# A change to a kernel

A Trainium2 kernel in raw Bass. Each change is traced through the code before it is run; then its result is given, and at the end why.

## The inputs

From the reference program:

~~~python
D_MODEL = 1024
BATCH = 1
SEQ = 512
DEPTH = 1
NSA_HEADS = 8
NSA_GROUPS = 2
HEADS_PER_GROUP = NSA_HEADS // NSA_GROUPS
HEAD_DIM = 64
NSA_WIDTH = NSA_HEADS * HEAD_DIM
KV_WIDTH = NSA_GROUPS * HEAD_DIM
CMP_BLOCK = 32
CMP_STRIDE = 16
CMP_HIDDEN = 256
SEL_BLOCK = 64
SEL_TOPK = 16
WINDOW = 512
Q_BLOCK = 64
ROPE_THETA = 10000.0
FORCED_SCORE = 1.0e4
NEG = -1.0e30
S5_WIDTH = D_MODEL // 2
S5_GROUP = 16
S5_GROUPS = S5_WIDTH // S5_GROUP
S5_STATE = 64
DT_MIN = 1.0e-3
DT_MAX = 1.0e-1
N_BRANCHES = 2
RMS_EPS = 1.0e-6
D_IN = NSA_WIDTH + 6 * KV_WIDTH + 3 * NSA_HEADS + NSA_WIDTH + 2 * S5_WIDTH + N_BRANCHES * D_MODEL
kernel_name = "hybrid_nsa_s5_gated_block"
~~~

The reference program's inputs, by name, type and shape:

~~~text
x: float32 [1, 512, 1024]
norm_g: float32 [1, 1024]
w_in: float32 [1, 1024, 4888]
cmp_pos_k: float32 [1, 32, 64]
cmp_pos_v: float32 [1, 32, 64]
cmp_w1_k: float32 [1, 2048, 256]
cmp_w2_k: float32 [1, 256, 64]
cmp_w1_v: float32 [1, 2048, 256]
cmp_w2_v: float32 [1, 256, 64]
s5_lam_re: float32 [1, 32, 64]
s5_lam_im: float32 [1, 32, 64]
s5_log_dt: float32 [1, 32]
s5_b_re: float32 [1, 32, 64, 16]
s5_b_im: float32 [1, 32, 64, 16]
s5_c_re: float32 [1, 32, 16, 64]
s5_c_im: float32 [1, 32, 16, 64]
s5_d: float32 [1, 512]
w_glu: float32 [1, 512, 512]
b_glu: float32 [1, 512]
w_proj_nsa: float32 [1, 512, 1024]
w_proj_s5: float32 [1, 512, 1024]
w_out: float32 [1, 1024, 1024]
final_g: float32 [1024]
~~~

## The kernel

This version passes the check below. Parts that the changes do not touch are left out, as marked.

~~~python
from contextlib import ExitStack
import concourse.bass as bass
from concourse import mybir
F32 = mybir.dt.float32
F32R = mybir.dt.float32r
ALU = mybir.AluOpType
ACT = mybir.ActivationFunctionType
AX_X = mybir.AxisListType.X
P = 128
T, D = 512, 1024
NT = T // P
KT = D // P
HEADS, GROUPS, DH = 8, 2, 64
HPG = HEADS // GROUPS
NC = 32
S5W = 512
SG, SC, SN = 32, 16, 64
CH = 4
NCH = T // CH
RUN, NRUN = 8, NCH // 8
RUN2 = 4
GP = SG // 2
# ... lines 23 to 30 left out
VAL_N = 2 * P + 3 * HEADS
NRAW, NSPLIT = 3, 2
# ... lines 33 to 42 stand in the diff
        b += [(f"pa{dp}", 1), (f"mga{2 * dp}", 1), (f"mga{2 * dp + 1}", 1)]
    b += [(f"wo{q}_{h}", 1) for q in range(4) for h in range(2)]
# ... lines 45 to 53 left out
def width(tiles):
    return sum(P * (i + 1) for i in tiles)
# ... lines 56 to 62 stand in the diff
    at = {}
    for job, (s0, s1) in FILL.items():
        n = 4 if job[:3] == "glu" else KT
        cuts = [n * k // (s1 - s0 + 1) for k in range(s1 - s0 + 2)]
# ... lines 67 to 73 stand in the diff
    uses, reads, jobs = [0] * 8, [0] * 8, {}
    def use(job, bank, nreads=1, nfills=1):
        before = reads[bank]
        uses[bank] += nfills
        reads[bank] += nreads
        jobs[job] = (bank, before, uses[bank], reads[bank])
    ring = [0]
    def pj(job, nreads=1, banks=tuple(range(8))):
        use(job, banks[ring[0] % len(banks)], nreads)
        ring[0] += 1
    for kt in range(KT):
        use(f"xT{kt}", kt)
# ... lines 86 to 123 stand in the diff
    for s in range(NS + LAG + 1):
        w = s - LAG
# ... lines 126 to 133 left out
        for job in FILL:
# ... lines 135 to 146 left out
def build_program(nc, a, out):
# ... lines 148 to 159 left out
    J = bank_plan()
    ctx = ExitStack()
    with ctx:
        def sb(name, shape, dt=F32):
# ... lines 164 to 182 left out
        qr = sb("qr", [P, HPG, T])
        m = shared("room_q", 2048, [("qn", [P, HPG, T], F32)], [("tmp", [P, 4, T], F32)])
        qn, tmp = m["qn"], m["tmp"]
        sg_nsa = tmp[:, 2:4, :]
        m = shared("room_k", 1024, [("bb", [P, 2, GP, SC], F32)], [("kr", [P, 2, T], F32)], [("gfin", [P, D], F32)])
        bb, kr, gfin = m["bb"], m["kr"], m["gfin"]
# ... lines 189 to 191 left out
        m = shared("room_flat", 2048,
                   [("flat_k", [P, 16, GROUPS, NC], F32), ("flat_v", [P, 16, GROUPS, NC], F32)],
                   [("peT", [P, GROUPS, NT, P], F32), ("e_cmp", [P, NT, HEADS, NC], F32)])
# ... lines 195 to 204 stand in the diff
                   [("prob", [P, 4, GROUPS, T], F32)],
                   [("m_hi", [P, KT, T], F32R)])
        b_rows, E, WT, prob, m_hi = m["b_rows"], (m["E_re"], m["E_nim"]), m["WT"], m["prob"], m["m_hi"]
        m = shared("room_3", 2 * GP * (RUN + 1) * NRUN,
                   [("X", [P, 2, GP, RUN + 1, NRUN], F32)],
                   [("z_hi", [P, 4, T], F32R), ("z_lo", [P, 4, T], F32R)],
                   [("m_lo", [P, KT, T], F32R)])
# ... lines 212 to 222 stand in the diff
        q_swap, sg_s5 = m["q_swap"], m["sg_s5"]
        m = shared("room_5", 640, [("KR", [P, GP, SC], F32), ("shift", [P, CH - 1, P], F32)],
                   [("hidn", [GROUPS * NC, 2, 256], F32)])
        KR, shift, hidn = m["KR"], m["shift"], m["hidn"]
        m = shared("room_6", 512, [("CS", [P, SG, SC], F32)], [("v_blk", [P, GROUPS, HPG * DH], F32)])
        CS, v_blk = m["CS"], m["v_blk"]
        causal = sb("causal", [P, T])
        ident = sb("ident", [P, P])
        CT = sb("CT", [P, 2, GP, SC])
# ... lines 232 to 234 left out
        d_col, bias_glu = pcol[:, 80:84], pcol[:, 84:88]
        powers_sb = sb("powers", [P, 2 * (CH + RUN + RUN2) * GP])
# ... lines 237 to 249 left out
        half_bias = sb("half_bias", [P, 4])
        rms = sb("rms", [P, 6, NT])
        ssq4 = sb("ssq4", [P, NT, 4])
        bank = [ctx.enter_context(nc.psum_tensor(f"bank{i}", [P, 512], F32)) for i in range(8)]
        sx_a, sx_b = bank[5], bank[6]
        table_at = {}
        for n, count in (("pw", CH), ("pq", RUN), ("ps", RUN2)):
# ... lines 257 to 261 left out
        pw_sb, pq_sb, ps_sb = (power_table(powers_sb, n) for n in ("pw", "pq", "ps"))
        pw, pq, ps = (power_table(bank[7], n) for n in ("pw", "pq", "ps"))
        sin_ps = bank[7]
        def sem(name):
            return ctx.enter_context(nc.semaphore(name))
        filled = [sem(f"bank{i}_filled") for i in range(8)]
        drained = [sem(f"bank{i}_drained") for i in range(8)]
        x_in = [sem(f"x{i}_in") for i in range(NT)]
        ident_in, consts_in, rows_in, dt_row_in, dt_spread, b_in, c_in, cmp_in, x_again, gfin_in, g_in_loaded = (sem(n) for n in (
            "ident_in", "consts_in", "rows_in", "dt_row_in", "dt_spread", "b_in", "c_in", "cmp_in", "x_again", "gfin_in", "g_in_loaded"))
        raw_full = [sem(f"raw{i}_full") for i in range(NRAW)]
        hi_done, lo_done, part_used = (sem(n) for n in ("w_hi_done", "w_lo_done", "w_part_used"))
        xs3_done = sem("x3_scaled")
        ssq_done, var_done, sqrt_done, xs_done, hhi_done = (sem(n) for n in (
            "ssq_done", "variance_done", "sqrt_done", "x_scaled", "hT_hi_done"))
        dve, act = sem("dve_chain"), sem("act_chain")
        s5_dt, s5_arg, s5_act, bb_built, w_first, w_built, e_built = (sem(n) for n in (
            "s5_dt", "s5_arguments", "s5_functions", "bb_built", "W_first_lag", "W_built", "E_built"))
# ... lines 280 to 286 stand in the diff
            "cmp_shifted", "cmp_exp", "cmp_masked", "exp_done", "prob_done", "pv_done"))
        bias_done, th_done, f_split, oT_split, m_split, r_done, fin_sq, fin_var, fin_sqrt, rg_done, root_done, stored = (sem(n) for n in (
            "half_bias_done", "tanh_done", "f_split", "oT_split", "merged_split", "residual_done", "final_squares", "final_variance",
            "final_sqrt", "times_gain", "final_root", "stored"))
        y_ready = [sem(f"out{i}_ready") for i in range(NT)]
        zhi_done, fhi_done = sem("z_hi_done"), sem("f_hi_done")
# ... lines 293 to 298 left out
        def bk(job):
            return bank[J[job][0]]
        def open_bank(eng, job):
            b, before, _, _ = J[job]
            if before:
                eng.wait_ge(drained[b], before)
        def fill(ins, job):
            ins.then_inc(filled[J[job][0]], 1)
        def wait_fill(eng, job):
            b, _, fills, _ = J[job]
# ... lines 309 to 317 stand in the diff
        def last_job(name):
            base = name.rstrip("0123456789")
# ... lines 320 to 339 left out
        raw_count, count = {}, [0] * NRAW
        for k, (n, _) in enumerate(blocks):
# ... lines 342 to 374 left out
        def _(sp):
            for i in range(NT):
                sp.dma_start(x_sb[:, i, :], a["x"][0, P * i:P * i + P, :]).then_inc(x_in[i], 16)
            def u_to_scratch():
                for t in range(4):
                    wait_drained(sp, f"u{t}")
# ... lines 381 to 389 stand in the diff
                        row = SN * par + SC * e
                        sp.dma_start(U_sh[row:row + SC], by_pos[par, CH - 1 - e]).then_inc(u_in, 16)
            def y_through_scratch():
                for m in range(8):
                    wait_drained(sp, f"Y{m}")
                by_pos = y_scr.rearrange("(q r c) s k -> r s c q k", r=2, c=SC)
                for par in range(2):
                    for j in range(CH):
                        for h in range(2):
                            row = SN * (par if h == 0 else 1 - par) + SC * j
                            gps = slice(GP // 2 * h, GP // 2 * h + GP // 2)
# ... lines 401 to 411 stand in the diff
                sp.dma_start(dt_in[0:GP, :], a["s5_log_dt"][0].rearrange("(q r) -> q r", r=2)).then_inc(dt_row_in, 16)
                for r, n in enumerate(("s5_lam_re", "s5_lam_im")):
                    sp.dma_start(par_rows[0:GP, r, :], a[n][0].rearrange("(q r) p -> q (r p)", r=2)).then_inc(rows_in, 16)
                for r, n in enumerate(("cmp_pos_k", "cmp_pos_v")):
                    sp.dma_start(par_rows[0:GP, 3 + r, :], a[n][0].rearrange("(k j) d -> k (j d)", j=2)).then_inc(rows_in, 16)
# ... lines 417 to 429 left out
            for k, (name, split) in enumerate(blocks):
# ... lines 431 to 445 left out
                elif name[:2] == "gn" or name[0] == "q":
                    c = COL[name[:-1]] + DH * int(name[-1])
                    w = a["w_in"][0].rearrange("(kt p) n -> p kt n", p=P)
                    for g in range(GROUPS):
                        sp.dma_start(dst[:, :, DH * g:DH * g + DH],
                                     w[:, :, c + HPG * DH * g:c + HPG * DH * g + DH]).then_inc(full, 16)
                elif name[:2] == "pa":
                    c = 256 * int(name[2])
                    for g in range(GROUPS):
                        w = a["w_proj_nsa"][0, HPG * DH * g:HPG * DH * g + HPG * DH, c:c + 256]
# ... lines 456 to 472 stand in the diff
                    sp.dma_start(r_sb[:, :, :], a["x"][0].rearrange("(i p) d -> p i d", p=P)).then_inc(x_again, 16)
                    sp.dma_start(gfin[:, :], a["final_g"].partition_broadcast(P)).then_inc(gfin_in, 16)
            for i in range(NT):
                sp.wait_ge(y_ready[i], 1)
                sp.dma_start(out[0, P * i:P * i + P, :], r_sb[:, i, :]).then_inc(stored, 16)
            sp.wait_ge(stored, 16 * NT)
# ... lines 479 to 512 left out
        def _(ac):
# ... lines 514 to 523 left out
            def after(name):
                if split_at[name] + NSPLIT < len(split_names):
                    split_hi(split_at[name] + NSPLIT)
            def evacuate(job, dst, src, func=ACT.Copy, **kw):
                wait_fill(ac, job)
                drain(nc.scalar.activation(dst, src, func, **kw), job)
# ... lines 530 to 563 left out
            ac.wait_ge(bb_built, 2)
            for ri in range(2):
# ... lines 566 to 590 stand in the diff
                if ri == 0:
                    evacuate(f"S{m}", into, src)
# ... lines 593 to 598 stand in the diff
                evacuate(f"V{i}", gate[:, i].rearrange("p h b -> p (h b)"), bk(f"V{i}")[:, 2 * P:VAL_N], ACT.Tanh, scale=0.5)
            after("val1")
            after("val2")
            ac.wait_ge(kr_done, 2)
# ... lines 603 to 626 stand in the diff
            def tanh_free(user):
                if tanh_user[0]:
                    wait_drained(ac, tanh_user[0])
                tanh_user[0] = user
            def fill_part(job):
                kind, t = job[:-1], int(job[-1])
                wait_fill(ac, job)
                tanh_free(job)
                bias = half_bias[:, t:t + 1] if kind == "glu" else 0.0
                nc.scalar.activation(tmp[:, 0, :], bk(job)[:, :], ACT.Tanh, scale=0.5, bias=bias).then_inc(th_done, 1)
                if kind != "glu":
                    after(job)
                elif t % 2:
                    after(f"glu{t // 2}")
            def copy_probs(w):
                n = width(steps[w][2])
                if w >= 2:
# ... lines 644 to 649 stand in the diff
                    copy_probs(w)
                if s < NS:
                    for g in range(GROUPS):
                        wait_drained(ac, f"S{g}_{s}")
                        for k, (i, c) in enumerate(tile_offsets(steps[s][2])):
                            pi = prob[:, s % 4, g, c:c + P * (i + 1)]
# ... lines 656 to 700 left out
        def _(pe):
# ... lines 702 to 711 left out
            def channel_major(job, name, wait_hT=False, kts=(0, KT)):
                w = weights(name)
                if kts[0] == 0:
                    open_bank(pe, job)
                for kt in range(*kts):
                    if wait_hT:
                        wait_drained(pe, f"xT{kt}")
                    ins = mm3(bk(job)[:, :], [v[:, kt, :] for v in w], hT(kt), kt == 0, kt == KT - 1)
                if kts[1] == KT:
                    fill(ins, job)
# ... lines 722 to 729 left out
            def four_transposes(job, sources):
                open_bank(pe, job)
                for n, src in enumerate(sources):
                    ins = nc.tensor.transpose(bk(job)[:, P * n:P * n + P], src, ident[:, :])
                fill(ins, job)
# ... lines 735 to 751 left out
            channel_major("u0", "u0", wait_hT=True)
            pe.wait_ge(b_in, 16 * 2)
            open_bank(pe, "B")
            for r in range(2):
# ... lines 756 to 775 stand in the diff
                ins = nc.tensor.matmul(bk("KR")[SN * par:SN * par + SN, SC * gp:SC * gp + SC],
# ... lines 777 to 782 stand in the diff
            for k in range(2):
                open_bank(pe, f"TT{k}")
                for jj in range(2):
                    j = 2 * k + jj
                    down = shift[:, j, :] if j < CH - 1 else ident[:, :]
                    ins = nc.tensor.matmul(bk(f"TT{k}")[:, 256 * jj:256 * jj + 256], down,
                                           KR[:, :, :].rearrange("p g c -> p (g c)"), start=True, stop=True,
# ... lines 790 to 812 stand in the diff
                for i in range(NT):
                    if n == 0:
                        open_bank(pe, f"V{i}")
                    for kt in range(k0, k1):
                        ins = mm3(bk(f"V{i}")[:, 0:VAL_N], hT(kt, slice(P * i, P * i + P)), [v[:, kt - k0, :] for v in w],
                                  kt == 0, kt == KT - 1)
                    if n == 2:
                        fill(ins, f"V{i}")
                if n < 2:
                    ins.then_inc(part_used, 1)
            def compress(i):
                pair = (("k", flat_k), ("v", flat_v))
                if i == 0:
                    pe.wait_ge(flat_zero, 2)
                    wait_drained(pe, "kc")
                    wait_drained(pe, "vc")
                    open_bank(pe, "H")
                w1 = {}
                for n, _ in pair:
                    k = block_at[f"w1{n}{i}"]
                    pe.wait_ge(raw_full[k % NRAW], raw_count[f"w1{n}{i}"])
                    w1[n] = view(raw, k % NRAW, (4, 256))
                for kk in range(4):
                    for r, (n, flat) in enumerate(pair):
                        ins = nc.tensor.matmul(bk("H")[SN * r:SN * r + SN, 0:256], flat[:, 4 * i + kk].rearrange("p g n -> p (g n)"),
                                               w1[n][:, kk, :], start=(i == 0 and kk == 0), stop=(i == 3 and kk == 3),
                                               skip_group_check=True)
                        if kk == 3 and i < 3:
# ... lines 841 to 852 stand in the diff
                for half in range(2):
# ... lines 854 to 860 stand in the diff
            for half in range(2):
                for g in range(GROUPS):
                    ins = nc.tensor.matmul(bk("KCMP")[DH * g:DH * g + DH, 0:NC], w2[:, 0, half, :],
                                           hid[:, 0, half, NC * g:NC * g + NC], start=(half == 0), stop=(half == 1),
                                           skip_group_check=True)
            fill(ins, "KCMP")
            open_bank(pe, "VCMP")
            for g in range(GROUPS):
                for r in range(HPG):
                    for half in range(2):
                        ins = nc.tensor.matmul(bk("VCMP")[NC * r:NC * r + NC, DH * g:DH * g + DH],
# ... lines 872 to 878 stand in the diff
            for m in range(2):
# ... lines 880 to 892 left out
            for n in range(4):
                for h in range(2):
                    open_bank(pe, f"Y{2 * n + h}")
                for k in range(2):
# ... lines 897 to 905 left out
                    for ri in range(2):
                        for h, par, gp, rows, dst in quads:
                            ins = nc.tensor.matmul(dst, E[ri][rows, gp].rearrange("p j c -> p (j c)"),
                                                   X[rows, ri, gp, 0:RUN, :].rearrange("p j m -> p (j m)"), start=False, stop=(ri == 1),
# ... lines 910 to 915 stand in the diff
                                            for i in range(NT)])
            wait_drained(pe, "VCMP")
# ... lines 918 to 1021 left out
        def _(ve):
            V = nc.vector
            chain = [0]
            def link(ins):
                chain[0] += 1
                ins.then_inc(dve, 1)
                ve.wait_ge(dve, chain[0])
            def tt(o, x, y, op):
                link(V.tensor_tensor(o, x, y, op))
# ... lines 1031 to 1034 left out
            MUL, ADD, SUB = ALU.mult, ALU.add, ALU.subtract
# ... lines 1036 to 1067 left out
            ts(N, N, MAGIC, None, SUB)
            stt(ARG, N, -PI_A, ARG, MUL, ADD)
# ... lines 1070 to 1083 stand in the diff
            tt(ARE, MAG, T1, MUL)
            tt(AIM, MAG, SIN, MUL)
# ... lines 1086 to 1103 left out
            for o, (z0, z1), op in ((bb[:, 0], (ZRE, ZIM), SUB), (bb[:, 1], (ZIM, ZRE), ADD)):
                drain(V.tensor_tensor(ta, b_re, per_channel(z0), MUL), "B")
                ins = V.tensor_tensor(tb, b_im, per_channel(z1), MUL)
                drain(ins, "B")
# ... lines 1108 to 1113 stand in the diff
                n = 1
                while n < count:
                    t0, t1 = pwt[:, 0, 0:n], pwt[:, 1, 0:n]
                    fr, fi = (dst[:, r, n - 1].unsqueeze(1).broadcast_to((P, n, GP)) for r in range(2))
                    tt(t0, dst[:, 0, 0:n], fr, MUL)
                    tt(t1, dst[:, 1, 0:n], fi, MUL)
                    tt(dst[:, 0, n:2 * n], t0, t1, SUB)
                    tt(t0, dst[:, 0, 0:n], fi, MUL)
                    tt(t1, dst[:, 1, 0:n], fr, MUL)
                    tt(dst[:, 1, n:2 * n], t0, t1, ADD)
# ... lines 1124 to 1133 stand in the diff
                link(V.tensor_tensor(pb, pi, xr if cross else xi, MUL))
                return pa, pb
# ... lines 1136 to 1173 stand in the diff
                    for g in range(GROUPS):
                        src = bk(job)[DH * g:DH * g + DH, :].rearrange("p (n k j) -> p j k n", k=8, j=2)
                        for kh in range(2):
                            ins = V.tensor_tensor(flat[to, 8 * kh:8 * kh + 8, g, 0:NC - 1], src[:, jp, :, kh:kh + NC - 1],
# ... lines 1178 to 1185 stand in the diff
                return v.unsqueeze(1).unsqueeze(3).broadcast_to((P, 2, GP, width))
            def step(dst, src, power, width):
# ... lines 1188 to 1194 left out
            def carry_in(dst, src, power, shape, done=None):
# ... lines 1196 to 1198 left out
                for r, (s0, s1), op in ((0, (src[0], src[1]), SUB), (1, (src[1], src[0]), ADD)):
# ... lines 1200 to 1202 left out
                    last = V.tensor_tensor(dst[r], dst[r], tb, op)
                    if r and done is not None:
# ... lines 1205 to 1212 stand in the diff
                step(ends[:, :, :, :, c], ends[:, :, :, :, c - 1], (pq[:, 0, RUN - 1], pq[:, 1, RUN - 1]), nb)
            for b in range(1, nb):
                step(ends[:, :, :, b, RUN2 - 1:RUN2], ends[:, :, :, b - 1, RUN2 - 1:RUN2], (ps[:, 0, RUN2 - 1], ps[:, 1, RUN2 - 1]), 1)
            shape = (P, GP, nb - 1, RUN2 - 1)
# ... lines 1217 to 1263 left out
            def fill_part(n, job):
                kind, t = job[:-1], int(job[-1])
                ve.wait_ge(th_done, n + 1)
                if job == "glu0":
                    ve.wait_ge(z_split, 4)
                if kind == "glu":
                    drain(V.scalar_tensor_tensor(out=z[:, t, :], in0=tmp[:, 0, :], scalar=1.0, in1=z[:, t, :],
                                                 op0=ADD, op1=MUL), job)
                    wait_drained(ve, job)
                    wait_drained(ve, f"gs{t}")
                    stt(z[:, t, :], z[:, t, :], 2.0, sg_s5[:, t, :], MUL, MUL)
                    V.tensor_copy(f_hi[:, t, :], z[:, t, :]).then_inc(fhi_done, 1)
                else:
                    drain(V.scalar_tensor_tensor(out=sg_nsa[:, t % 2, :], in0=tmp[:, 0, :], scalar=1.0, in1=bk(job)[:, :],
                                                 op0=ADD, op1=MUL), job)
            def gate_pair(c):
# ... lines 1280 to 1284 left out
                drain(V.tensor_tensor(tmp[:, 1, :], bk(job)[:, :], sg_nsa[:, c % 2, :], MUL), job)
                wait_drained(ve, job)
                V.tensor_copy(oT_hi[:, c, :], tmp[:, 1, :]).then_inc(ohi_done, 1)
# ... lines 1288 to 1294 stand in the diff
                for k, (i, c) in enumerate(tile_offsets(steps[s][2])):
                    n = P * (i + 1)
                    drain(V.tensor_tensor_reduce(prob[:, s % 4, g, c:c + n], bk(job)[:, c:c + n], causal[:, T - n:T], 1.0,
# ... lines 1298 to 1396 left out
    cos, sin = np.cos(ang).astype(f), np.sin(ang).astype(f)
    cos2, sin2 = np.tile(cos, (4, 1)), np.tile(np.concatenate([-sin, sin]), (2, 1))
    rope = np.stack([cos2 * f(-0.125), cos2, sin2], axis=1)
# ... lines 1400 to 1428 left out
~~~

## The check

Each version is built for the chip and then run in the instruction-level simulator with its race detector on. The run must end, and the outputs must be finite and agree with the reference within bounds. A version can fail by a data race, a semaphore race, a deadlock, NaN or inf, wrong values, a read of memory that it has not written, or a refusal by the build. The simulator fills memory that was never written with NaN and refuses most reads of bytes that still belong to an earlier tile.

## Change 1, to the kernel above

~~~diff
--- before.py
+++ after.py
@@ -33,10 +33,10 @@
 BLK = 1024
 def weight_blocks():
     b = [(f"u{t}", 1) for t in range(4)] + [(f"q{t}", 1) for t in range(4)]
-    b += [(n, 1) for n in ("ksl", "kwi", "kc", "vc")]
-    for i, n in enumerate(("val0", "val1", "val2", "gs0")):
+    b += [(n, 1) for n in ("ksl", "kwi", "kc", "vc", "val0")]
+    for i, n in enumerate(("val1", "val2", "gs0", "gs1")):
         b += [(n, 1), (f"w1k{i}", 0), (f"w1v{i}", 0)]
-    b += [(n, 1) for n in ( "gs1", "gs2", "gs3", "gn0", "gn1", "gn2", "glu0", "gn3", "glu1")]
+    b += [(n, 1) for n in ("gs2", "gs3", "gn0", "gn1", "gn2", "glu0", "gn3", "glu1")]
     for dp in range(4):
         parts = [(f"pb{dp}", 1), (f"mgb{2 * dp}", 1), (f"mgb{2 * dp + 1}", 1)]
         b += parts[1:] + parts[:1] if dp == 0 else parts
@@ -56,7 +56,7 @@
 def tile_offsets(tiles):
     return [(i, width(tiles[:k])) for k, i in enumerate(tiles)]
 VAL_KT = [(0, 3), (3, 6), (6, 8)]
-FILL = dict(gn0=(0, 2), gn1=(4, 6), gn2=(8, 10), glu0=(12, 13), glu1=(15, 16), gn3=(18, 20), glu2=(22, 23), glu3=(24, 25),
+FILL = dict(gn1=(1, 4), gn2=(7, 10), glu0=(12, 13), glu1=(15, 16), gn3=(18, 20), glu2=(22, 23), glu3=(24, 25),
             MB0=(26, 27))
 FILL_BANK = dict(glu3=0, MB0=1)
 def fill_pieces():
@@ -67,7 +67,6 @@
         for k in range(s1 - s0 + 1):
             at[s0 + k] = (job, cuts[k], cuts[k + 1])
     return at
-SWAP_BEHIND = ["q3", "ksl", "kwi", "kc", "vc", "val0"]
 D_TERM_AT, GELU_AT, Z_SPLIT_AT = (4, 5), (5, 6), (6, 7)
 LAG = 3
 def bank_plan():
@@ -86,38 +85,46 @@
     use("PAR", 0)
     use("u0", 1)
     use("B", 2, 4)
+    for t, b in ((1, 0), (2, 1)):
+        use(f"u{t}", b)
     for r in range(2):
         use(f"CT{r}", 3 + r, 3)
-    for t, b in ((1, 0), (2, 1), (3, 0)):
-        use(f"u{t}", b)
-    for t, b in enumerate((3, 4, 2, 0)):
-        use(f"q{t}", b, 2)
-    use("ksl", 1, 2)
-    use("kwi", 3, 2)
-    for m in range(4):
-        use(f"WT{m}", (4, 2)[m % 2])
-    use("KR", 4)
-    use("kc", 0, 8)
-    use("TT0", 2)
-    use("TT1", 4)
-    use("vc", 1, 8)
-    for m in range(8):
-        use(f"S{m}", (2, 4, 3)[m % 3], 1 + m % 2)
-    for i, b in enumerate((2, 4, 3, 0)):
+    use("u3", 0)
+    use("q0", 3, 2)
+    use("q1", 4, 2)
+    use("WT0", 1)
+    use("WT1", 0)
+    use("q2", 2, 2)
+    use("WT2", 1)
+    use("WT3", 0)
+    use("KR", 6)
+    use("q3", 3, 2)
+    for m, b in enumerate((4, 0, 1, 2)):
+        use(f"S{m}", b, 1 + m % 2)
+    use("ksl", 6)
+    for m, b in enumerate((4, 0, 1, 2)):
+        use(f"S{4 + m}", b, 1 + m % 2)
+    use("kwi", 3)
+    use("kc", 4, 8)
+    use("TT0", 0)
+    use("TT1", 1)
+    use("vc", 2, 8)
+    for i, b in enumerate((0, 1, 3, 4)):
         use(f"V{i}", b, 2)
-    use("H", 1, 2)
-    use("gs0", 2)
-    use("HT", 4)
-    use("gs1", 3)
-    use("gs2", 1)
-    use("KCMP", 4, GROUPS)
-    use("VCMP", 0, 4)
-    use("gs3", 2)
-    for m, b in enumerate((3, 1)):
+    use("H", 2, 2)
+    use("gs0", 0)
+    use("gs1", 1)
+    use("gs2", 4)
+    use("HT", 3)
+    use("gs3", 0)
+    use("KCMP", 3, GROUPS)
+    use("VCMP", 1, 4)
+    for m, b in enumerate((2, 3)):
         use(f"SCC{m}", b, 2)
     for m in range(8):
-        use(f"Y{m}", (2, 4, 5, 6, 7)[m % 5])
-    for g, b in enumerate((3, 1)):
+        use(f"Y{m}", (4, 0, 5, 6, 7)[m % 5])
+    use("gn0", 1)
+    for g, b in enumerate((3, 2)):
         use(f"PET{g}", b)
     steps = attention_steps()
     NS = len(steps)
@@ -195,10 +202,10 @@
         flat_k, flat_v, peT, e_cmp = (m[n] for n in ("flat_k", "flat_v", "peT", "e_cmp"))
         m = shared("room_1", 4096,
                    [("W", [P, SG, CH, SC], F32), ("pb_sb", [P, 512], F32), ("k_swap", [P, 2, T], F32)],
-                   [("U_sh", [P, GP, NCH], F32), ("Y_sb", [P, GP, NCH], F32)],
+                   [("below_y", [P, GP, NCH], F32), ("Y_sb", [P, GP, NCH], F32)],
                    [("oT_hi", [P, 4, T], F32R), ("oT_lo", [P, 4, T], F32R)])
-        W, pb_sb, k_swap, U_sh, Y_sb, oT_hi, oT_lo = (
-            m[n] for n in ("W", "pb_sb", "k_swap", "U_sh", "Y_sb", "oT_hi", "oT_lo"))
+        W, pb_sb, k_swap, Y_sb, oT_hi, oT_lo = (
+            m[n] for n in ("W", "pb_sb", "k_swap", "Y_sb", "oT_hi", "oT_lo"))
         m = shared("room_2", 4096,
                    [("b_rows", [P, 2, P, SC], F32)],
                    [("E_re", [P, GP, CH, SC], F32), ("E_nim", [P, GP, CH, SC], F32), ("WT", [P, GP, P], F32)],
@@ -212,11 +219,11 @@
         X, z_hi, z_lo, m_lo = m["X"], m["z_hi"], m["z_lo"], m["m_lo"]
         m = shared("room_4", 4096,
                    [("rows", [P, 7, P], F32), ("dt_in", [P, 2], F32)],
-                   [("TT", [P, GP, CH, SC], F32)],
+                   [("TT", [P, GP, CH, SC], F32), ("below_u", [P, 1024], F32), ("U_sh", [P, GP, NCH], F32)],
                    [("yT", [P, 4, T], F32)],
                    [("f_hi", [P, 4, T], F32R), ("f_lo", [P, 4, T], F32R)])
         par_rows, dt_in = m["rows"], m["dt_in"]
-        TT, yT, f_hi, f_lo = (m[n] for n in ("TT", "yT", "f_hi", "f_lo"))
+        TT, U_sh, yT, f_hi, f_lo = (m[n] for n in ("TT", "U_sh", "yT", "f_hi", "f_lo"))
         m = shared("room_t", 2048, [("rope", [P, 3, T], F32)], [("z", [P, 4, T], F32)])
         rope, z = m["rope"], m["z"]
         m = shared("room_m", 2048, [("q_swap", [P, HPG, T], F32)], [("sg_s5", [P, 4, T], F32)])
@@ -280,7 +287,7 @@
         u_out, u_in, scan_done, y_out, y_in, yd_done, z_done, z_split = (sem(n) for n in (
             "u_scratch_out", "U_in", "scan_done", "y_scratch_out", "y_in", "y_with_D", "z_done",
             "z_split"))
-        swap_in, sin_set = [sem(f"halves{n}_swapped_in") for n in range(HPG + 2)], sem("sine_in_psum")
+        halves_swapped, sin_set = sem("halves_swapped"), sem("sine_in_psum")
         qr_done, kr_done, gate_done, flat_zero, vz_done = (sem(n) for n in (
             "q_roped", "k_roped", "gates_done", "flat_zeroed", "v_blk_zeroed"))
         cs_done, ce_done, cm_done, e_done, p_done, pv_done = (sem(n) for n in (
@@ -309,9 +316,6 @@
             eng.wait_ge(filled[b], fills)
         def drain(ins, job):
             ins.then_inc(drained[J[job][0]], 1)
-        def wait_copied(eng, job):
-            b, before, _, _ = J[job]
-            eng.wait_ge(drained[b], before + 1)
         def wait_drained(eng, job):
             b, _, _, reads = J[job]
             eng.wait_ge(drained[b], reads)
@@ -381,9 +385,6 @@
                     sp.dma_start(u_scr[P * t:P * t + P], u_perm[:, t]).then_inc(u_out, 16)
             def u_from_scratch():
                 sp.wait_ge(u_out, 64)
-                for m in range(4):
-                    wait_drained(sp, f"WT{m}")
-                wait_drained(sp, "KR")
                 by_pos = u_scr.rearrange("(q r c) s k -> r s c q k", r=2, c=SC)
                 for par in range(2):
                     for e in range(CH):
@@ -401,11 +402,6 @@
                             sp.dma_start(by_pos[par, j][:, gps], Y_sb[row:row + SC, gps]).then_inc(y_out, 16)
                 sp.wait_ge(y_out, 16 * 4 * CH)
                 sp.dma_start(yT[:, :, :], y_scr.rearrange("(t p) s k -> p t (s k)", p=P)).then_inc(y_in, 16)
-            def swap_halves(n, job, dst, src):
-                wait_copied(sp, job)
-                for at in range(4):
-                    to = 32 * (at ^ 1)
-                    sp.dma_start(dst[to:to + 32], src[32 * at:32 * at + 32]).then_inc(swap_in[n], 16)
             def load(dst, src, s):
                 sp.dma_start(dst, src).then_inc(s, 16)
             def parameter_rows():
@@ -456,17 +452,11 @@
                         sp.dma_start(dst[DH * g:DH * g + DH], w.rearrange("(r d) n -> d r n", d=DH)).then_inc(full, 16)
                 else:
                     sp.dma_start(dst, src).then_inc(full, 16)
-                if name in SWAP_BEHIND:
-                    n = SWAP_BEHIND.index(name)
-                    if n < HPG:
-                        swap_halves(n, f"q{n}", q_swap[:, n, :], qn[:, n, :])
-                    else:
-                        swap_halves(n, ("ksl", "kwi")[n - HPG], k_swap[:, n - HPG, :], kr[:, n - HPG, :])
+                if name == "q2":
+                    u_to_scratch()
                 if name == "q3":
-                    u_to_scratch()
-                if name == "vc":
                     u_from_scratch()
-                if name == "gn1":
+                if name == "gn3":
                     y_through_scratch()
                 if name == "pb1":
                     sp.wait_ge(oT_split, 4)
@@ -566,25 +556,22 @@
                 for par in range(2):
                     nc.scalar.activation(w4[SN * ri:SN * ri + SN, par, :, 0, :], bb[SN * par:SN * par + SN, ri], ACT.Copy)\
                         .then_inc(w_first, 1)
-            def copy_out(job, dst, scale):
-                evacuate(job, dst, bk(job)[:, :], scale=scale)
+            def swap_halves(job, dst, at):
+                to = 32 * (at ^ 1)
+                nc.scalar.activation(dst[to:to + 32], bk(job)[32 * at:32 * at + 32, :], ACT.Copy).then_inc(halves_swapped, 1)
+            def copy_out(job, swap):
+                wait_fill(ac, job)
+                for at in range(2):
+                    swap_halves(job, swap, at)
                 after(job)
-            for t in range(4):
-                copy_out(f"q{t}", qn[:, t, :], -0.125)
-                if t == 1:
-                    ac.wait_ge(w_built, 8)
-                    nc.scalar.activation(sin_ps[:, :], rope[:, 2, :], ACT.Copy).then_inc(sin_set, 1)
-            for b, job in enumerate(("ksl", "kwi")):
-                copy_out(job, kr[:, b, :], 1.0)
-            for m in range(4):
+                for at in range(2, 4):
+                    swap_halves(job, swap, at)
+            def query(r):
+                copy_out(f"q{r}", q_swap[:, r, :])
+                evacuate(f"q{r}", qn[:, r, :], bk(f"q{r}")[:, :], scale=-0.125)
+            def lag_weights(m):
                 evacuate(f"WT{m}", WT[:, 4 * m:4 * m + 4, :].rearrange("p a b -> p (a b)"), bk(f"WT{m}")[:, :])
-            evacuate("KR", KR[:, :, :].rearrange("p a b -> p (a b)"), bk("KR")[:, 0:GP * SC])
-            after("kc")
-            for k in range(2):
-                evacuate(f"TT{k}", TT[:, :, 2 * k:2 * k + 2, :].rearrange("p g j c -> p j g c"),
-                         bk(f"TT{k}")[:, :].rearrange("p (j g c) -> p j g c", j=2, c=SC))
-            after("vc")
-            for m in range(8):
+            def states(m):
                 ri, quarter = m % 2, m // 2
                 into = X[:, ri, 4 * quarter:4 * quarter + 4, 1:RUN + 1, :].rearrange("p q j m -> p q (j m)")
                 src = bk(f"S{m}")[:, :].rearrange("p (q k) -> p q k", k=NCH)
@@ -593,6 +580,29 @@
                 else:
                     for par in range(2):
                         evacuate(f"S{m}", into[SN * par:SN * par + SN], src[SN * (1 - par):SN * (1 - par) + SN])
+            query(0)
+            ac.wait_ge(consts_in, 16 * 4)
+            ac.wait_ge(w_built, 8)
+            nc.scalar.activation(sin_ps[:, :], rope[:, 2, :], ACT.Copy).then_inc(sin_set, 1)
+            query(1)
+            for m in (0, 1):
+                lag_weights(m)
+            query(2)
+            for m in (2, 3):
+                lag_weights(m)
+            evacuate("KR", KR[:, :, :].rearrange("p a b -> p (a b)"), bk("KR")[:, 0:GP * SC])
+            query(3)
+            for m in range(4):
+                states(m)
+            copy_out("ksl", k_swap[:, 0, :])
+            for m in range(4, 8):
+                states(m)
+            copy_out("kwi", k_swap[:, 1, :])
+            after("kc")
+            for k in range(2):
+                evacuate(f"TT{k}", TT[:, :, 2 * k:2 * k + 2, :].rearrange("p g j c -> p j g c"),
+                         bk(f"TT{k}")[:, :].rearrange("p (j g c) -> p j g c", j=2, c=SC))
+            after("vc")
             after("val0")
             for i in range(NT):
                 evacuate(f"V{i}", v_tok[:, i].rearrange("p b c -> p (b c)"), bk(f"V{i}")[:, 0:2 * P])
@@ -603,24 +613,30 @@
             def gate_s5(t):
                 evacuate(f"gs{t}", sg_s5[:, t, :], bk(f"gs{t}")[:, :], ACT.Silu)
                 after(f"gs{t}")
-            gate_s5(0)
+            for t in range(2):
+                gate_s5(t)
             for r, n in enumerate(("HK", "HV")):
                 evacuate("H", hidn[:, r, :], bk("H")[SN * r:SN * r + SN, 0:256], ACT.Gelu_apprx_tanh)
+            gate_s5(2)
             evacuate("HT", hid[:, :, :, :].rearrange("p r h n -> p (r h n)"), bk("HT")[:, 0:256])
-            gate_s5(1)
             ac.wait_ge(kc_zero, 1)
+            gate_s5(3)
             for g in range(GROUPS):
                 rows = slice(DH * g, DH * g + DH)
                 evacuate("KCMP", kcT[rows, g, :], bk("KCMP")[rows, 0:NC])
-            gate_s5(2)
-            gate_s5(3)
-            for m in range(2):
+            def cmp_exp(m):
                 ac.wait_ge(cs_done, m + 1)
                 e = e_cmp[:, 2 * m:2 * m + 2]
                 nc.scalar.activation(e, e, ACT.Exp, scale=-1.0).then_inc(ce_done, 1)
-            for m in range(8):
+            def copy_y(m):
                 gp = GP // 2 * (m % 2) + m // 2 * 2
                 evacuate(f"Y{m}", Y_sb[:, gp:gp + 2, :].rearrange("p a b -> p (a b)"), bk(f"Y{m}")[:, 0:2 * NCH])
+            for m in range(4):
+                copy_y(m)
+            cmp_exp(0)
+            for m in range(4, 8):
+                copy_y(m)
+            cmp_exp(1)
             for g in range(GROUPS):
                 evacuate(f"PET{g}", peT[:, g].rearrange("p i q -> p (i q)"), bk(f"PET{g}")[:, :])
             tanh_user = [None]
@@ -644,6 +660,7 @@
                     ac.wait_ge(pv_done, 2 * (w - 1))
                 evacuate(f"PT1_{w}", probT[:, 2 * (w % 2) + 1, 0:n], bk(f"PT1_{w}")[:, 0:n])
             ac.wait_ge(bias_done, 1)
+            fill_part("gn0")
             for s in range(NS + LAG + 1):
                 w = s - LAG
                 if 0 <= w < NS:
@@ -756,20 +773,30 @@
                 for c in range(SC):
                     n = GP * (SC * r + c)
                     ins = nc.tensor.transpose(bk("B")[:, n:n + GP], b_rows[0:GP, r, :, c], ident[0:GP, 0:GP])
+                if r == 0:
+                    channel_major("u1", "u1")
             fill(ins, "B")
+            channel_major("u2", "u2")
             pe.wait_ge(c_in, 16 * 2)
             for r in range(2):
                 open_bank(pe, f"CT{r}")
                 for t in range(4):
                     ins = nc.tensor.transpose(bk(f"CT{r}")[0:SN, P * t:P * t + P], c_nat[:, r, t, :], ident[:, :])
                 fill(ins, f"CT{r}")
-            for n in ("u1", "u2", "u3", "q0", "q1", "q2", "q3", "ksl", "kwi"):
+            for n in ("u3", "q0", "q1"):
                 channel_major(n, n)
+            def lag_weights(m):
+                four_transposes(f"WT{m}", [W[:, 2 * gp:2 * gp + 2].rearrange("p g e c -> p (g e c)")
+                                           for gp in range(4 * m, 4 * m + 4)])
             pe.wait_ge(w_built, 8)
             pe.wait_ge(w_first, 4)
-            for m in range(4):
-                four_transposes(f"WT{m}", [W[:, 2 * gp:2 * gp + 2].rearrange("p g e c -> p (g e c)")
-                                           for gp in range(4 * m, 4 * m + 4)])
+            for m in (0, 1):
+                lag_weights(m)
+            channel_major("q2", "q2")
+            for m in (2, 3):
+                lag_weights(m)
+            wait_drained(pe, "CT0")
+            wait_drained(pe, "CT1")
             open_bank(pe, "KR")
             for g in range(SG):
                 gp, par = g // 2, g % 2
@@ -777,6 +804,30 @@
                                        W[:, g].rearrange("p e c -> p (e c)"), CS[:, g, :], start=True, stop=True,
                                        skip_group_check=True)
             fill(ins, "KR")
+            channel_major("q3", "q3")
+            def states(quarter):
+                for ri in range(2):
+                    open_bank(pe, f"S{2 * quarter + ri}")
+                for k in range(4):
+                    gp = 4 * quarter + k
+                    for ri in range(2):
+                        for par in range(2):
+                            rows = slice(SN * par, SN * par + SN)
+                            to = SN * (par if ri == 0 else 1 - par)
+                            ins = nc.tensor.matmul(bk(f"S{2 * quarter + ri}")[to:to + SN, NCH * k:NCH * k + NCH],
+                                                   WT[rows, gp, SN * ri:SN * ri + SN], U_sh[rows, gp, :],
+                                                   start=True, stop=True, skip_group_check=True)
+                            if k == 3 and par == 1:
+                                fill(ins, f"S{2 * quarter + ri}")
+            pe.wait_ge(u_in, 16 * 2 * CH)
+            for m in range(4):
+                wait_drained(pe, f"WT{m}")
+            for quarter in (0, 1):
+                states(quarter)
+            channel_major("ksl", "ksl")
+            for quarter in (2, 3):
+                states(quarter)
+            channel_major("kwi", "kwi")
             channel_major("kc", "kc")
             pe.wait_ge(consts_in, 16 * 4)
             wait_drained(pe, "KR")
@@ -790,23 +841,6 @@
                                            skip_group_check=True)
                 fill(ins, f"TT{k}")
             channel_major("vc", "vc")
-            pe.wait_ge(u_in, 16 * 2 * CH)
-            for m in range(4):
-                wait_drained(pe, f"WT{m}")
-            for quarter in range(4):
-                for ri in range(2):
-                    open_bank(pe, f"S{2 * quarter + ri}")
-                for k in range(4):
-                    gp = 4 * quarter + k
-                    for ri in range(2):
-                        for par in range(2):
-                            rows = slice(SN * par, SN * par + SN)
-                            to = SN * (par if ri == 0 else 1 - par)
-                            ins = nc.tensor.matmul(bk(f"S{2 * quarter + ri}")[to:to + SN, NCH * k:NCH * k + NCH],
-                                                   WT[rows, gp, SN * ri:SN * ri + SN], U_sh[rows, gp, :],
-                                                   start=True, stop=True, skip_group_check=True)
-                            if k == 3 and par == 1:
-                                fill(ins, f"S{2 * quarter + ri}")
             def token_values(n):
                 w = weights(f"val{n}")
                 k0, k1 = VAL_KT[n]
@@ -841,12 +875,16 @@
                             ins.then_inc(part_used, 1)
                         elif kk == 3 and r == 1:
                             fill(ins, "H")
-            for n in range(3):
-                token_values(n)
-                compress(n)
+            token_values(0)
+            token_values(1)
+            compress(0)
+            token_values(2)
+            compress(1)
             channel_major("gs0", "gs0")
+            compress(2)
+            channel_major("gs1", "gs1")
             compress(3)
-            channel_major("gs1", "gs1")
+            channel_major("gs2", "gs2")
             wait_drained(pe, "H")
             open_bank(pe, "HT")
             for r in range(2):
@@ -854,7 +892,7 @@
                     c = 64 * (2 * r + half)
                     ins = nc.tensor.transpose(bk("HT")[:, c:c + 64], hidn[:, r, P * half:P * half + P], ident[0:64, 0:64])
             fill(ins, "HT")
-            channel_major("gs2", "gs2")
+            channel_major("gs3", "gs3")
             pe.wait_ge(cmp_in, 16 * 2)
             wait_drained(pe, "HT")
             open_bank(pe, "KCMP")
@@ -872,7 +910,6 @@
                                                hid[:, 1, half, NC * g:NC * g + NC], w2[:, 1, half, :],
                                                start=(half == 0), stop=(half == 1), skip_group_check=True)
             fill(ins, "VCMP")
-            channel_major("gs3", "gs3")
             wait_drained(pe, "KCMP")
             for t in range(4):
                 wait_drained(pe, f"q{t}")
@@ -910,6 +947,7 @@
                                                    skip_group_check=True)
                             if k == 1 and ri == 1 and par == 1:
                                 fill(ins, f"Y{2 * n + h}")
+            channel_major("gn0", "gn0")
             pe.wait_ge(cm_done, 1)
             for g in range(GROUPS):
                 four_transposes(f"PET{g}", [e_cmp[:, i, HPG * g:HPG * g + HPG, :].rearrange("p h c -> p (h c)")
@@ -1070,14 +1108,6 @@
             stt(ARG, N, -PI_B, ARG, MUL, ADD)
             stt(ARG, N, -PI_C, ARG, MUL, ADD)
             V.tensor_scalar(ARG, ARG, 3.1415925, -3.1415925, ALU.min, ALU.max).then_inc(s5_arg, 1)
-            for r in range(2):
-                wait_fill(ve, f"CT{r}")
-                sign = (1.0, -1.0)[r]
-                cv = bk(f"CT{r}")[0:SN, :]
-                drain(V.tensor_scalar(CS[SN * r:SN * r + SN].rearrange("p g c -> p (g c)"), cv, sign, None, MUL), f"CT{r}")
-                cv = cv.rearrange("p (q r c) -> p r q c", r=2, c=SC)
-                for par in range(2):
-                    drain(V.tensor_scalar(CT[SN * par:SN * par + SN, r], cv[:, par], sign, None, MUL), f"CT{r}")
             ve.wait_ge(s5_act, 3)
             tt(T1, SINH, SINH, MUL)
             ts(T1, T1, -2.0, 1.0, MUL, ADD)
@@ -1108,6 +1138,14 @@
                 ve.wait_ge(drained[J["B"][0]], J["B"][1] + (2 if op is SUB else 4))
                 V.tensor_tensor(o, ta, tb, op).then_inc(bb_built, 1)
                 ve.wait_ge(bb_built, 1 if op is SUB else 2)
+            for r in range(2):
+                wait_fill(ve, f"CT{r}")
+                sign = (1.0, -1.0)[r]
+                cv = bk(f"CT{r}")[0:SN, :]
+                drain(V.tensor_scalar(CS[SN * r:SN * r + SN].rearrange("p g c -> p (g c)"), cv, sign, None, MUL), f"CT{r}")
+                cv = cv.rearrange("p (q r c) -> p r q c", r=2, c=SC)
+                for par in range(2):
+                    drain(V.tensor_scalar(CT[SN * par:SN * par + SN, r], cv[:, par], sign, None, MUL), f"CT{r}")
             def powers(dst, base_re, base_im, count):
                 link(V.tensor_copy(dst[:, 0, 0], base_re))
                 link(V.tensor_copy(dst[:, 1, 0], base_im))
@@ -1124,10 +1162,10 @@
                     n *= 2
             powers(pw_sb, ARE, AIM, CH)
             link(V.tensor_copy(pw[:, :, :, :], pw_sb[:, :, :, :]))
-            def products(n, re, im, cross, qs):
+            def products(table, n, re, im, cross, qs):
                 shape = (P, GP // 2, n, SC)
                 size = GP // 2 * n * SC
-                pr, pi = (pw[:, r, 0:n, qs].rearrange("p k q -> p q k").unsqueeze(3).broadcast_to(shape) for r in range(2))
+                pr, pi = (table[:, r, 0:n, qs].rearrange("p k q -> p q k").unsqueeze(3).broadcast_to(shape) for r in range(2))
                 xr, xi = (v[:, qs].unsqueeze(2).broadcast_to(shape) for v in (re, im))
                 pa, pb = (t[:, 0:size].rearrange("p (q k c) -> p q k c", q=GP // 2, k=n) for t in (sx_a, pb_sb))
                 link(V.tensor_tensor(pa, pr, xi if cross else xr, MUL))
@@ -1136,38 +1174,31 @@
             halves = (slice(0, GP // 2), slice(GP // 2, GP))
             for ri in range(2):
                 for h, qs in enumerate(halves):
-                    pa, pb = products(CH - 1, bb[:, 0], bb[:, 1], ri == 1, qs)
+                    pa, pb = products(pw, CH - 1, bb[:, 0], bb[:, 1], ri == 1, qs)
                     for par in range(2):
                         rows = slice(SN * par, SN * par + SN)
                         V.tensor_tensor(w4[SN * ri:SN * ri + SN, par, qs, 1:CH, :], pa[rows], pb[rows],
                                         ADD if ri else SUB).then_inc(w_built, 1)
                     ve.wait_ge(w_built, 4 * ri + 2 * h + 2)
-            def build_e():
-                for cross, op in ((False, ADD), (True, SUB)):
-                    for h, qs in enumerate(halves):
-                        pa, pb = products(CH, CT[:, 0], CT[:, 1], cross, qs)
-                        V.tensor_tensor(E[int(cross)][:, qs], pa, pb, op).then_inc(e_built, 1)
-                        ve.wait_ge(e_built, 2 * int(cross) + h + 1)
+            def build_e(cross, h):
+                pa, pb = products(pw_sb, CH, CT[:, 0], CT[:, 1], cross, halves[h])
+                V.tensor_tensor(E[int(cross)][:, halves[h]], pa, pb, SUB if cross else ADD).then_inc(e_built, 1)
+                ve.wait_ge(e_built, 2 * int(cross) + h + 1)
             ve.wait_ge(consts_in, 16 * 4)
-            ve.wait_ge(sin_set, 1)
-            def rotate(n, job, dst, swap, cos, done, count):
-                wait_copied(ve, job)
-                ve.wait_ge(swap_in[n], 64)
+            def rotate(n, job, dst, swap, sine, cos, done, count):
+                wait_fill(ve, job)
+                ve.wait_ge(halves_swapped, 4 * (n + 1))
+                tt(sx_a[:, :], swap, sine, MUL)
                 drain(V.tensor_tensor(dst, bk(job)[:, :], cos, MUL), job)
-                tt(sx_a[:, :], swap, sin_ps[:, :], MUL)
                 wait_drained(ve, job)
                 V.tensor_tensor(dst, dst, sx_a[:, :], ADD).then_inc(done, 1)
                 ve.wait_ge(done, count)
-            for r in range(HPG):
-                rotate(r, f"q{r}", qr[:, r, :], q_swap[:, r, :], rope[:, 0, :], qr_done, r + 1)
-            for b, job in enumerate(("ksl", "kwi")):
-                rotate(HPG + b, job, kr[:, b, :], k_swap[:, b, :], rope[:, 1, :], kr_done, b + 1)
-            powers(pq_sb, pw_sb[:, 0, CH - 1], pw_sb[:, 1, CH - 1], RUN)
-            powers(ps_sb, pq_sb[:, 0, RUN - 1], pq_sb[:, 1, RUN - 1], RUN2)
-            for dst, src in ((pw, pw_sb), (pq, pq_sb), (ps, ps_sb)):
-                link(V.tensor_copy(dst[:, :, :, :], src[:, :, :, :]))
-            V.tensor_scalar(half_bias[:, :], bias_glu[:, :], 0.5, None, MUL).then_inc(bias_done, 1)
-            for r, (job, flat) in enumerate((("kc", flat_k), ("vc", flat_v))):
+            def rotate_q(r):
+                rotate(r, f"q{r}", qr[:, r, :], q_swap[:, r, :], sin_ps[:, :], rope[:, 0, :], qr_done, r + 1)
+            def rotate_k(b, sine):
+                rotate(HPG + b, ("ksl", "kwi")[b], kr[:, b, :], k_swap[:, b, :], sine, rope[:, 1, :], kr_done, b + 1)
+            def flatten(r):
+                job, flat = (("kc", flat_k), ("vc", flat_v))[r]
                 wait_fill(ve, job)
                 for jp in range(2):
                     to = slice(DH * jp, DH * jp + DH)
@@ -1178,8 +1209,20 @@
                                                   pos[to, r, 8 * kh:8 * kh + 8].unsqueeze(2).broadcast_to((DH, 8, NC - 1)),
                                                   ADD)
                             drain(ins, job)
-            wait_drained(ve, "vc")
-            build_e()
+            ve.wait_ge(sin_set, 1)
+            rotate_q(0)
+            rotate_q(1)
+            powers(pq_sb, pw_sb[:, 0, CH - 1], pw_sb[:, 1, CH - 1], RUN)
+            rotate_q(2)
+            powers(ps_sb, pq_sb[:, 0, RUN - 1], pq_sb[:, 1, RUN - 1], RUN2)
+            V.tensor_scalar(half_bias[:, :], bias_glu[:, :], 0.5, None, MUL).then_inc(bias_done, 1)
+            build_e(False, 0)
+            rotate_q(3)
+            build_e(False, 1)
+            build_e(True, 0)
+            rotate_k(0, sin_ps[:, :])
+            for dst, src in ((pw, pw_sb), (pq, pq_sb), (ps, ps_sb)):
+                link(V.tensor_copy(dst[:, :, :, :], src[:, :, :, :]))
             for m in range(8):
                 wait_drained(ve, f"S{m}")
             def per_group(v, width):
@@ -1205,8 +1248,18 @@
                         last.then_inc(done, 1)
                     else:
                         link(last)
-            for j in range(2, RUN + 1):
+            def run_step(j):
                 step(X[:, :, :, j, :], X[:, :, :, j - 1, :], (pw[:, 0, CH - 1], pw[:, 1, CH - 1]), NRUN)
+            run_step(2)
+            run_step(3)
+            rotate_k(1, rope[:, 2, :])
+            run_step(4)
+            flatten(0)
+            run_step(5)
+            flatten(1)
+            build_e(True, 1)
+            for j in range(6, RUN + 1):
+                run_step(j)
             ends = X[:, :, :, RUN, :].rearrange("p r q (b c) -> p r q b c", c=RUN2)
             nb = NRUN // RUN2
             for c in range(1, RUN2):
@@ -1288,7 +1341,8 @@
             for m in range(8):
                 wait_fill(ve, f"Y{m}")
             ve.wait_ge(kr_done, 2)
-            fills = 0
+            fill_part(0, "gn0")
+            fills = 1
             def masked(s, g):
                 job = f"S{g}_{s}"
                 wait_fill(ve, job)
~~~

### Trace

1. Hunks in order.
- `weight_blocks`: `val0` goes ahead; the `w1k/w1v` pairs follow `val1, val2, gs0, gs1`.
- `FILL`: loses `gn0`, and the gn1 and gn2 spans move. `SWAP_BEHIND` is dropped.
- `bank_plan`: new banks. KR and ksl sit in bank 6, and ksl and kwi have one read.
- Rooms: `U_sh` moves from room_1 to room_4.
- Semaphores: `swap_in[]` becomes `halves_swapped`; `wait_copied` goes.
- SP: the WT/KR waits leave `u_from_scratch`, the DMA half-swap is removed, and the scratch trips move to q2, q3 and gn3.
- ScalarE: it swaps halves straight from PSUM, the order is new, `cmp_exp` mixes with Y copies, and `gn0` precedes the steps.
- TensorE: new order, with states before ksl, kwi and kc.
- VectorE: CT is read after `bb`, E uses `pw_sb`, `rotate` is rewritten, and rotations, scan steps and flattening interleave. `fills` starts at 1.

2. Blocks. TensorE runs val0, val1, compress(0), val2, compress(1), gs0, compress(2), gs1, compress(3). The list gives the same order. `part_used` now reads 1 (val0), 2 (val1), 4 (compress 0), 6, 8, where it read 1, 3, 4, 6, 8. The waits on it are left out, so no verdict is drawn from them.

3. Banks, taken in TensorE order.
- Bank 0: PAR, u1, u3, WT1, WT3, S1, S5, TT0, V0, gs0, gs3, Y1, Y6.
- Bank 3: CT0, q0, q3, kwi, V2, HT, KCMP, SCC1, PET0.
- Bank 4: CT1, q1, S0, S4, kc, V3, gs2, Y0, Y5.
- Bank 2: B, q2, S3, S7, vc, H, SCC0, PET1.
- Bank 1: u0, u2, WT0, WT2, S2, S6, TT1, V1, gs1, VCMP, gn0.
- Bank 6: KR, ksl, Y3.

Each matches the program order, so each `open_bank` waits for its true predecessor. Bank 6 is also `sx_b`. The scan follows `rotate_k(0)`, whose product drains ksl, so the scan's use of it is ordered. Where `pwt` lives is left out.

4. Does `U_sh` overlap live bytes? Room_4 holds TT 0..1023, `below_u` 1024..2047 and `U_sh` 2048..4095 words. The earlier `rows` plus `dt_in` end at 898. The later `yT` ends at 2048, and `f_lo` comes long after the Y matmuls. W remains in room_1 at 0..2047, so dropping the WT/KR waits is closed by the disjoint ranges. `k_swap` and `pb_sb` lie under `Y_sb`; ScalarE writes `Y_sb` only after Y fills, and those matmuls read the scanned X, whose scan has steps after `rotate_k(1)` and `build_e(True, 1)` in the printed order.

5. Is there a cycle around the queries? ScalarE query(0) waits for q0. TensorE needs CT0 drained, which VectorE does after `bb`, and B is already filled. ScalarE then waits `w_built` 8, and VectorE waits for `sin_set` only after that. q3 needs both reads of q0: the ScalarE `evacuate` and `rotate_q(0)`. Both are reachable. ScalarE drains S0..S3 before `copy_out("ksl")`, so S4..S7 can open. No circle appears here.

6. `halves_swapped`: ScalarE adds 4 per job in the order q0, q1, q2, q3, ksl, kwi. The waits are 4(n+1): 4, 8, 12, 16, 20, 24. One engine in strict FIFO makes every increment, so the counts match.

7. Who orders the two readers of a query bank? After the fourth swap ScalarE runs `evacuate(f"q{r}", qn...)`. VectorE waits `halves_swapped`, forms `tt(sx_a, swap, sine, MUL)`, then reads `bk(job)`. The old `wait_copied(ve, job)` ordered this read after the ScalarE copy, and it is gone. The Trainium skill's PSUM page counts reads against reads in one bank and quadrant as a collision. ScalarE's copy of 512 elements starts at once, while VectorE first spends a 512-element product and a `dve` wait; by the listed costs (172 + 512 cycles at 1.2 GHz is about 570 ns, against at least 650 ns) the copy tends to end first. The conflict is unordered yet narrowly avoided in time, so it stays possible rather than certain.

8. What values does the new swap carry? Previously `copy_out(f"q{t}", qn[:, t, :], -0.125)` scaled the query and the DMA swapped `qn`, so `q_swap` held -0.125 times the swapped query. Now `nc.scalar.activation(dst[to:to + 32], bk(job)[32 * at:32 * at + 32, :], ACT.Copy)` has no scale, and `copy_out(job, swap)` passes none. `q_swap` therefore holds +1 times the swapped query.

9. Does another factor make up for it? The host table is `np.stack([cos2 * f(-0.125), cos2, sin2])`, unchanged. `sin_ps` is a plain Copy of `rope[:, 2, :]`. `rotate_q` passes `sin_ps[:, :]` and `rope[:, 0, :]`. The result is `qr = -0.125*q*cos + 1*swap(q)*sin`, where the old one was `-0.125*(q*cos + swap(q)*sin)`. The sine term is -8 times what it should be.
- r = 0: position 0 has sin 0 and is right. Position 1 at the fastest frequency has sin 0.84, so it is already wrong.
- r = 1 and r = 3 take the same lines.

Keys are unaffected: their old scale was 1.0 and `rope[:, 1, :]` is unscaled.

10. Does the error reach the output? `qr` is the roped query of the attention scores, while `qn` keeps -0.125 for the compressed branch. The error alters softmax weights at nearly all positions. It is finite, since softmax normalises.

11. Remaining places.
- `sin_ps` shares bank 7 with the power tables. `rotate_k(0, sin_ps)` precedes the copy back and `rotate_k(1, rope[:, 2, :])` follows it, so both are sound. E reads `pw_sb`, and its `e_built` waits run 1, 2, 3, 4.
- `sg_s5` over `q_swap` is closed by `ac.wait_ge(kr_done, 2)`.
- `gn0`: TensorE fills it after SCC, so tanh into `tmp` over `qn` is ordered. `th_done` 1 meets `fill_part(0, "gn0")`.
- `cmp_exp(0)` now follows four Y copies. If VectorE waited for `ce_done` before the scan ended this would lock, but those lines are left out.
- SP at gn3: its slot was gn1's, split by `after("gs3")` before Y, so it can load.

12. Weighing. The lost -0.125 on the swapped query is certain on every schedule and nothing printed restores it. The unordered read pair of step 7 is only possible, and the `part_used` and `ce_done` questions rest on unseen lines. The forecast is a run that ends with finite outputs outside the bounds; a reported PSUM conflict is the second candidate.

Verdict before the run: it gives wrong values (chance of passing: 5 in 100).

### Result

The version failed with a data race.

~~~text
PsumBankConflict: PSUM bank conflict (core 0): DVE READ(bank4) and the earlier Activation READ(bank4) both use PSUM bank 4, partitions 0-31, and nothing orders them: the earlier instruction is Activation instruction #49 and engine DVE is only synchronized with Activation instructions through #48.
Prior Instruction I-512 : ACT Activation wait:S[bank4_filled]>=3 out=[dt.float32@qn_set+512:[[2048, 128], [1, 512]]] in=[dt.float32@bank4_set:[[512, 128], [1, 512]], 0, -0.125, 0] func=ActivationFunctionType.Copy  update:S[bank4_drained]++1
Current Instruction I-4083 : DVE TensorTensor wait:S[dve_chain]>=57 out=[dt.float32@qr_set+512:[[2048, 128], [1, 512]]] in=[dt.float32@bank4_set:[[512, 128], [1, 512]], dt.float32@rope_set:[[1536, 128], [1, 512]]] op=AluOpType.mult  update:S[bank4_drained]++1
~~~

## Trying a fix

Step 7: in bank 4, I-512, Activation #49, is the -0.125 copy of `q1`; I-4083 is VectorE's `rotate_q(1)` read. The last swap, #48, is all that `halves_swapped` covers, so the patch moves the copy ahead of the swaps. Steps 8 and 9 also hold; the swaps regain -0.125.

~~~diff
--- before.py
+++ after.py
@@ -557,17 +557,17 @@
                     nc.scalar.activation(w4[SN * ri:SN * ri + SN, par, :, 0, :], bb[SN * par:SN * par + SN, ri], ACT.Copy)\
                         .then_inc(w_first, 1)
-            def swap_halves(job, dst, at):
+            def swap_halves(job, dst, at, scale):
                 to = 32 * (at ^ 1)
-                nc.scalar.activation(dst[to:to + 32], bk(job)[32 * at:32 * at + 32, :], ACT.Copy).then_inc(halves_swapped, 1)
-            def copy_out(job, swap):
+                nc.scalar.activation(dst[to:to + 32], bk(job)[32 * at:32 * at + 32, :], ACT.Copy, scale=scale).then_inc(halves_swapped, 1)
+            def copy_out(job, swap, scale=1.0):
                 wait_fill(ac, job)
                 for at in range(2):
-                    swap_halves(job, swap, at)
+                    swap_halves(job, swap, at, scale)
                 after(job)
                 for at in range(2, 4):
-                    swap_halves(job, swap, at)
+                    swap_halves(job, swap, at, scale)
             def query(r):
-                copy_out(f"q{r}", q_swap[:, r, :])
                 evacuate(f"q{r}", qn[:, r, :], bk(f"q{r}")[:, :], scale=-0.125)
+                copy_out(f"q{r}", q_swap[:, r, :], -0.125)
             def lag_weights(m):
                 evacuate(f"WT{m}", WT[:, 4 * m:4 * m + 4, :].rearrange("p a b -> p (a b)"), bk(f"WT{m}")[:, :])
~~~

The fourth swap now comes last of ScalarE's five reads of each query bank, so `halves_swapped` at 4(n+1) orders VectorE's read after all of them. Both drains remain, and the bank still reopens only after VectorE's read. Both terms of `qr` carry -0.125; keys keep 1.0. No count or space total changes. The risk is a second fault hidden so far: the home of `pwt` against bank 6, or the `ce_done` order, both resting on left-out lines. Chance of passing: 72 in 100.

The patched version passed the check.

In the run the race detector reported no unordered pair, and the outputs agree within bounds; the patched version was not run on a chip. Moving the `qn` copy ahead of the swaps cures the fault. It gives up the overlap of the `qn` copy with VectorE's sine product; a VectorE wait for that copy, placed after the product, would keep it. The -0.125 on the swaps rests on the arithmetic, as no run tested it alone.

## Why change 1 failed

A wait for a count raised by an engine's compute instructions covers those instructions and the compute that engine ran before them, not a read that it issues later. Before the change `wait_copied(ve, job)` held VectorE behind the query copy; for `q0` alone `sin_set`, issued after `query(0)`, still does. The message and the Trainium skill's PSUM page agree that two engines' reads of one bank and quadrant need an order. A chip is exposed whenever the reads overlap; whether these would is not run.

The trace in hindsight. Step 7 found the exact pair and the missing `wait_copied(ve, job)`, then set it aside by a duration estimate: "unordered yet narrowly avoided in time, so it stays possible rather than certain". The check runs a race detector, and its message says that "nothing orders them", so durations do not excuse the pair. The missing order was already certain from the printed lines. Step 12 therefore ranked it wrongly below the values.

Step 7 also treated every query alike, though `sin_set` orders `q0` and leaves `q1` as the first exposed. Step 1 is inexact where it puts the states before ksl: quarters 0 and 1 come before it, and quarters 2 and 3 come after it and before kwi. The verdict does not turn on this.

The reasoning on the second fault, in steps 8 to 10, is sound by the code. No run reached the comparison of outputs with that fault in place. The patched version does not have it. The bank lists of step 3 and the counts of step 6 hold on recounting.

To carry over. When a change replaces a wait on an engine's last access to a PSUM bank by a counter that the engine's earlier instructions raise, check which instruction meets the new count and whether a later access to the same bank and quadrant remains unordered. An estimated gap in time does not order such a pair.
